# A change to a kernel

A Trainium2 kernel in raw Bass. Each change is traced through the code before it is run; then its result is given, and at the end why.

## The inputs

From the reference program:

~~~python
D_MODEL = 1024
BATCH = 1
SEQ = 256
DEPTH = 2
GRID_W = 64
CTX_LEN = 256
N_MIXERS = 2
N_MAMBA = (DEPTH + 1) // 2
N_HYENA = DEPTH // 2
DEEPNORM_ALPHA = (2 * DEPTH) ** 0.25
DEEPNORM_BETA = (8 * DEPTH) ** -0.25
LN_EPS = 1e-5
RMS_EPS = 1e-5
SSM_INNER = 2 * D_MODEL
SSM_HEAD_DIM = 64
SSM_HEADS = SSM_INNER // SSM_HEAD_DIM
SSM_GROUPS = 4
SSM_STATE = 128
SSM_CHUNK = 128
SSM_CONV = 3
SSM_CONV_DIM = SSM_INNER + 2 * SSM_GROUPS * SSM_STATE
SSM_IN_DIM = SSM_INNER + SSM_CONV_DIM + 2 * SSM_HEADS
HYENA_ORDER = 2
HYENA_SHORT = 3
HYENA_EMB = 33
HYENA_FF = 64
HYENA_INNER_MLPS = 2
HYENA_STEEP_DECAY = 0.3
HYENA_GENTLE_DECAY = 1.5
HYENA_TARGET = 1e-2
HYENA_NORM_EPS = 1e-6
PEER_HEADS = 8
PEER_NKEYS = 128
PEER_EXPERTS = PEER_NKEYS * PEER_NKEYS
PEER_DK = 256
PEER_TOPK = 16
PEER_BLOCK = 128
kernel_name = 'hybrid_ssd_hyena_peer_dit'
~~~

The reference program's inputs, by name, type and shape:

~~~text
x: float32 [1, 256, 1024]
c: float32 [1, 1024]
ctx: float32 [1, 256, 1024]
c_ctx: float32 [1024]
ada_w: float32 [2, 1024, 6144]
ada_b: float32 [2, 6144]
ln_g: float32 [2, 2, 1024]
ln_b: float32 [2, 2, 1024]
m_w_in: float32 [1, 1024, 5184]
m_conv_w: float32 [1, 3, 3, 3072]
m_conv_b: float32 [1, 3072]
m_a_log: float32 [1, 2, 32]
m_dt_bias: float32 [1, 2, 32]
m_d: float32 [1, 32]
m_norm_w: float32 [1, 2048]
m_w_out: float32 [1, 2048, 1024]
h_w_in: float32 [1, 1024, 3072]
h_conv_w: float32 [1, 3, 3072]
h_conv_b: float32 [1, 3072]
h_f_w1: float32 [1, 33, 64]
h_f_b1: float32 [1, 64]
h_f_w2: float32 [1, 2, 64, 64]
h_f_b2: float32 [1, 2, 64]
h_f_w3: float32 [1, 64, 4096]
h_freq: float32 [1, 64]
h_bias: float32 [1, 2, 1024]
h_w_out: float32 [1, 1024, 1024]
p_wq: float32 [2, 1024, 2048]
p_k1: float32 [2, 8, 128, 128]
p_k2: float32 [2, 8, 128, 128]
p_u: float32 [2, 16384, 1024]
p_v: float32 [2, 16384, 1024]
~~~

## The kernel

This version passes the check below. Parts that the changes do not touch are left out, as marked.

~~~python
import math
from contextlib import ExitStack
import concourse.bass as bass
from concourse import mybir
F32 = mybir.dt.float32
F32R = mybir.dt.float32r
U32 = mybir.dt.uint32
ACT = mybir.ActivationFunctionType
ALU = mybir.AluOpType
AX = mybir.AxisListType
P = 128
D = 1024
KD = D // P
T = 256
TT = T // P
GRID_W = 64
ROWS = T // GRID_W
DEPTH = 2
ALPHA = (2 * DEPTH) ** 0.25
EPS = 1e-5
INNER = 2 * D
# ... lines 22 to 29 left out
PARTS = 6
# ... lines 31 to 48 left out
PH = 8
NK = 128
TOPK = 16
# ... lines 52 to 55 left out
RING = 4
# ... lines 57 to 62 left out
HELD_ROWS = 22
PSTEPS = TT * PH
# ... lines 65 to 70 stand in the diff
V_HCW, V_HCB, V_HB, V_C, V_AB = 256, 328, 352, 368, 384
V_LAG = V_AB + DEPTH * ADA_TILES
# ... lines 73 to 78 left out
FC_WS, FC_WD, FC_W1, FC_COLS = 1536, 1664, 1792, 1920
# ... lines 80 to 86 left out
    def use(self, key, bank):
        assert key not in self.where, key
        self.where[key] = (bank, self.count[bank], 0)
        self.count[bank] += 1
# ... lines 91 to 93 left out
        for key, bank in uses:
# ... lines 95 to 99 left out
    def __call__(self, key, i=0):
# ... lines 101 to 105 left out
        self.blocks, self.done = [], []
# ... lines 107 to 114 left out
        self.sem, self.n = sem, 0
# ... lines 116 to 123 left out
def build_in(nc, A, out, ctx):
    sems = {}
    def sem(name):
        if name not in sems:
            sems[name] = ctx.enter_context(nc.semaphore(name))
        return sems[name]
# ... lines 130 to 133 left out
    xres = sb(ctx, "x_residual", [P, TT, D])
    wring = [sb(ctx, f"weight_block{s}", [P, 2048]) for s in range(RING)]
    lnb = sb(ctx, "ln_gain_bias", [P, 2, D])
    gate = [sb(ctx, f"gate{j}", [P, D]) for j in range(2)]
# ... lines 138 to 140 left out
    ada = [sb(ctx, f"modulation_columns{l}", [P, PARTS, KD]) for l in range(DEPTH)]
    ada_c = sb(ctx, "context_modulation_columns", [P, 2, KD])
    lnt = sb(ctx, "layer_norm_tmp", [P, 2, 512])
    small = sb(ctx, "layer_norm_small", [P, TT, 24])
    folded = sb(ctx, "folded_bias", [P, KD])
    banks = ctx.enter_context(nc.psum_tensor("bank", [P, 8, 512], F32))
    ps = [banks[:, b, :] for b in range(8)]
# ... lines 148 to 150 left out
    with ExitStack() as s:
# ... lines 152 to 180 left out
        with ExitStack() as x:
            sb(x, "first_x_tokens_", [P, 2, INNER])
            out_w = [sb(x, f"out_weights{j}", [P, 2, D]) for j in range(2)]
            uT = sb(x, "output_input_T", [P, TT, INNER // P, P])
            out_w += [sb(x, f"out_weights{j}", [P, 2, D]) for j in range(2, 6)]
    out_w = [bcT[:, :, :].rearrange("p a b -> p (a b)").rearrange("p (k c) -> p k c", k=2),
# ... lines 187 to 220 left out
    with ExitStack() as s:
        tT = sb(s, "t_T", [P, KD, T])
# ... lines 223 to 225 left out
        sc = sb(s, "scores", [P, PH, TT, 2, NK])
# ... lines 227 to 231 left out
        topv = sb(s, "top_values", [P, 2, TOPK])
        topi = sb(s, "top_indices", [P, 2, TOPK], U32)
# ... lines 234 to 237 left out
        pair = sb(s, "selected_pair", [P, 2, TOPK])
# ... lines 239 to 241 left out
        left = sb(s, "scores_left", [P, 2, NK])
# ... lines 243 to 249 left out
        fc = sb(s, "filter_constants", [P, 2 * D])
# ... lines 251 to 262 left out
    with ExitStack() as s:
# ... lines 264 to 275 left out
        hv = sb(s, "hyena_v_T", [P, KD, T])
# ... lines 277 to 284 left out
    def spectrum(o, i, c):
        if i == 4:
            return gate[2 * o][:, c]
        n = 4 * o + i
        return wring[n // 2][:, (n % 2) * D + c.start:(n % 2) * D + c.stop]
    plan = BankPlan()
    full = [sem(f"bank{b}_full") for b in range(8)]
    read = [sem(f"bank{b}_read") for b in range(8)]
    def plan_peer(l):
        work_, sums = (2, 0) if l else (0, 2)
        for t in range(TT):
            for j in range(2):
                plan.use(("tT", l, t, j), (4, 0)[t] + j)
        for c in range(2):
            plan.use(("q0", l, 0, c), 6 + c)
            plan.use(("sc0", l, 0, c), 2 + c)
        for r in range(1, PH):
            tiled = () if l or r not in BY_TILE else (0,)
            plan.use(("q1", l, 0) if r == 1 else ("q", l, r, *tiled), 3 if r == 1 else work_ + r % 2)
            plan.use(("sc1", l, 0) if r == 1 else ("sc", l, r, *tiled), 6 + r % 2)
            if l == 0 and r == 3:
                plan.use(("q1", l, 1), work_ + 1)
                plan.use(("sc1", l, 1), 7)
            if r == 2:
                plan.use(("q0", l, 1), work_)
                plan.use(("sc0", l, 1), 6)
# ... lines 311 to 387 left out
    for i, b in enumerate(HYENA_BLOCKS):
# ... lines 389 to 395 left out
        if i == 8:
            for h in range(2):
                plan.use(("gate", 1, 0, h), 2 + h)
    plan_inv(1, 0)
    plan_inv(1, 1)
    for h in range(2):
        plan.use(("gate", 1, 1, h), 2 + h)
    for j in range(4):
        plan.use(("hout", j), (6, 7, 0, 1)[j])
    plan_peer(1)
    weight_ring = Ring(wring, [sem(f"weight_block{s}_loaded") for s in range(RING)])
    query_rings = [Ring([w], [sem(f"query_block{b}_loaded")]) for b, w in ((4, late_scores), (5, fc), (6, silu_and_products))]
    hyena_ring = Ring(hring, [sem(f"hyena_weight_block{s}_loaded") for s in range(HYENA_RING)])
    def columns(name, b):
        return A[name][b].rearrange("p (k c) -> p k c", k=KD)
# ... lines 411 to 421 left out
    def stage(name, b0, aps, done, ring=weight_ring):
# ... lines 423 to 467 left out
    uv_loaded = [sem(f"expert_rows{j}_loaded") for j in range(UVR)]
# ... lines 469 to 472 left out
    def wait_read(eng, key, i=0):
        b, n = plan(key, i)
        eng.wait_ge(read[b], n + 1)
    def wait_full(eng, key, i=0):
        b, n = plan(key, i)
        eng.wait_ge(full[b], n + 1)
# ... lines 479 to 485 stand in the diff
        return [(k, PAIR) for k in range(0, TOPK - PAIR, PAIR)] + [(k, 1) for k in range(TOPK - PAIR, TOPK)]
# ... lines 487 to 497 left out
    def weights_lo(eng, tt, name, hi, lo, q):
        eng.wait_ge(sem("weights_hi"), SPLIT[name] + q + 1)
        j = q % len(hi)
        tt(lo[j][:, :, :], half_block(name, q), hi[j][:, :, :].bitcast(F32), ALU.subtract).then_inc(sem("weights_lo"), 1)
# ... lines 502 to 508 left out
    def _(sp):
# ... lines 510 to 514 left out
        def weights(n0, n1, ring=weight_ring):
            for n in range(n0, n1):
                if n >= len(ring.buffers):
                    sp.wait_ge(*ring.done[n - len(ring.buffers)])
                slot = ring.slot(n)[0]
                k = ring.blocks[n].shape[1]
                dst = ring.buffers[slot][:, :].rearrange("p (k c) -> p k c", k=k)
                sp.dma_start(dst, ring.blocks[n]).then_inc(ring.loaded[slot], 16)
        def at(*key):
            return place[key][1]
# ... lines 525 to 560 left out
        sp.dma_start(one_or_pair, A["scan_constants"][:, 0:P]).then_inc(sem("scan_constants_in"), 16)
        sp.dma_start(sums_rest[2 * HEADS:P, :], A["scan_constants"][2 * HEADS:P, P:]).then_inc(sem("scan_constants_in"), 16)
        sp.dma_start(xres[:], A["x"].rearrange("o (t p) d -> p (o t) d", p=P)).then_inc(sem("x_in"), 16)
# ... lines 564 to 568 left out
        for b in (4, 5):
            sp.dma_start(out_w[b], rows("m_out_blocks", b)).then_inc(sem(f"out_weights{b}_in"), 16)
        sp.wait_ge(sem("scan_mixed"), 1)
        for b in range(OUT_BLOCKS):
            if b not in (4, 5):
                sp.dma_start(out_w[b], rows("m_out_blocks", b)).then_inc(sem(f"out_weights{b}_in"), 16)
            if b + 3 < 8:
                weights(at("z", b + 2) + 1, at("z", b + 3) + 1)
        sp.wait_ge(sem("sine"), 3)
        sp.dma_start(hdram, hid[:, 0, :]).then_inc(sem("hidden_stored"), 16)
        weights(at("z", 7) + 1, at("ada1_rows", 6))
        def keys(l):
# ... lines 581 to 597 stand in the diff
            sp.dma_start(hidden[side * HY_FF:(side + 1) * HY_FF, :], hdram).then_inc(sem("filter_in"), 16)
        ln_row(0)
        def filter_piece(m):
# ... lines 601 to 607 left out
            sp.dma_start(w3, halves(A["filter_weights"][m])).then_inc(sem("filter_weights_in"), 16)
            if o == 0:
                sp.dma_start(delta, A["decay_rates"][h * 512:(h + 1) * 512].partition_broadcast(P).rearrange("p (r c) -> p r c", r=2)).then_inc(sem("decay_rates_in"), 16)
# ... lines 611 to 614 left out
        for j in range(HYENA_RING):
            sp.wait_ge(sem("combined"), n - UVR + 1 + j + 1)
# ... lines 617 to 642 left out
    def _(pe):
        mm = nc.tensor.matmul
        def begin(key, i=0):
            b, n = plan(key, i)
            pe.wait_ge(read[b], n)
            return b
# ... lines 649 to 755 left out
        for d in range(2):
            chunks = (0, 1, 2) if d == 0 else (1, 0, 3)
# ... lines 758 to 826 left out
        for j in range(8):
# ... lines 828 to 833 left out
                gate_rows(0, 0)
# ... lines 835 to 868 stand in the diff
                last.then_inc(full[b], 1)
        def first_queries(l, t, c, k0, k1):
            w = block_in(pe, place[("wq", l), 0])
            key = ("q0", l, t) if t else ("q0", l, t, c)
            b = begin(key) if (c == 0 or t == 0) and k0 == 0 else plan(key)[0]
            for k in range(k0, k1):
                if c == 0 and k % 4 == 0:
                    wait_read(pe, ("tT", l, t, k // 4))
                last = mm(ps[b][:, c * P:(c + 1) * P], w[:, k * BLK + c * P:k * BLK + (c + 1) * P], tT[:, k, t * P:(t + 1) * P],
                          start=(k == 0), stop=(k == KD - 1))
            if (c == 1 or t == 0) and k1 == KD:
                last.then_inc(full[b], 1)
        def first_half_scores(l, a):
            if a == 0:
                pe.wait_ge(sem("keys_in"), 16 * (l + 1))
            wait_read(pe, ("q0", l, 0, a))
            b = begin(("sc0", l, 0, a))
            mm(ps[b][:, a * P:(a + 1) * P], qT[0][:, a, 0:P], kT[:, PH * a, :], start=True, stop=True).then_inc(full[b], 1)
# ... lines 887 to 892 left out
        def second_queries(l, t, c, k0, k1):
# ... lines 894 to 898 left out
            if c == 1 and k1 == KD:
                last.then_inc(full[b], 1)
        def second_scores(l, t):
            wait_read(pe, ("q1", l, t))
            b = begin(("sc1", l, t))
# ... lines 904 to 911 stand in the diff
                last.then_inc(full[b], 1)
        def peer(l):
            def queries(r, c, k0, k1):
# ... lines 915 to 919 left out
                for k in range(k0, k1):
                    if r == (2 if l else 4) and c == 0 and k % 4 == 0:
                        wait_read(pe, ("tT", l, 1, k // 4))
# ... lines 923 to 949 left out
            def combine(s_, k):
# ... lines 951 to 953 left out
                for h in range(2):
                    key = ("peer_out", l, 2 * t + h)
# ... lines 956 to 969 left out
            def filter_products(m, second, k):
                if not second and k in (1, 8):
                    t = k // 8
                    if t == 0:
                        pe.wait_ge(sem("filter_weights_in"), 16 * (m + 1))
                        pe.wait_ge(sem("filter_in"), 48)
                    for side in range(2):
                        b = begin(("hflt", m, t, side))
                        f = slice(side * HY_FF, (side + 1) * HY_FF)
                        mm(ps[b][:, :], hidden[f, t * P:(t + 1) * P], w3[f, :, :], start=True, stop=True).then_inc(full[b], 1)
# ... lines 980 to 985 left out
                elif second and k in (1, 3, 7, 9, 11):
# ... lines 987 to 989 left out
                    for t in range(TT):
# ... lines 991 to 999 stand in the diff
                    token_rows(l, 1)
                late = BY_TILE[r - PH] if l == 0 and 0 <= r - PH < len(BY_TILE) else None
# ... lines 1002 to 1013 stand in the diff
                        if k == chunks[-1] + 2:
                            tile_scores(r, 0)
                    elif r < PH and k in chunks:
                        n = chunks.index(k)
# ... lines 1018 to 1033 left out
                        first_scores(l, 1)
                    if l == 0 and s_ == 3 and k == 2:
# ... lines 1036 to 1057 stand in the diff
            w = block_in(pe, place["hin", n])
            b = plan(("hu", n))[0] if t else begin(("hu", n))
# ... lines 1060 to 1133 left out
        signal_spectrum(1, 1, (0,))
        hyena_half(7, 1)
# ... lines 1136 to 1165 stand in the diff
        peer(1)
    @block.gpsimd
    def _(pool):
        def peer(l):
            for s_ in range(PSTEPS):
                for k in range(TOPK):
                    if s_ == 0 and k == 0:
                        pool.wait_ge(sem("first_experts_chosen"), l + 1)
                    elif k == (8 if s_ == 0 else 0):
                        pool.wait_ge(sem("experts_chosen"), l * PSTEPS + s_ + 1)
# ... lines 1176 to 1191 stand in the diff
        f = nc.scalar.activation
        def copy_out(key, out_, in_=None, func=ACT.Copy, **kw):
            b = wait_full(act, key)
            f(out_, ps[b][:, :] if in_ is None else in_(ps[b]), func, **kw).then_inc(read[b], 1)
# ... lines 1196 to 1212 left out
        def gate_copy(l, j):
            for h in range(2):
                copy_out(("gate", l, j, h), gate[j + l * j][:, h * 512:(h + 1) * 512])
# ... lines 1216 to 1245 left out
        for q in range(XBC_CT + 2):
# ... lines 1247 to 1267 left out
            if q < XBC_CT:
# ... lines 1269 to 1275 left out
                f(cacc[q % 3][:, c0:2 * T], ps[b][:, c0:2 * T], ACT.Identity, scale=conv_tap(q, 1, 1),
                  bias=vec[:, V_CB + ct:V_CB + ct + 1]).then_inc(read[b], 1)
# ... lines 1278 to 1337 left out
        def normed(g):
            for j in (2 * g, 2 * g + 1):
                b = wait_full(act, ("uT", j))
                for c in range(2):
                    ct = 2 * j + c
                    last = f(uT[:, :, ct, :], ps[b][:, c * T:(c + 1) * T].rearrange("p (t n) -> p t n", t=TT), ACT.Identity,
                             scale=vec[:, V_NW + ct:V_NW + ct + 1])
# ... lines 1345 to 1369 left out
        def ln_root(l, j, t):
            act.wait_ge(sem("ln_variance"), TT * (2 * l + j) + t + 1)
            f(small[:, t, 15:16], small[:, t, 14:15], ACT.Sqrt).then_inc(sem("ln_root"), 1)
        ln_root(0, 0, 0)
        def peer(l):
# ... lines 1375 to 1380 left out
            def copy_queries(r):
                if r == 2:
                    for a in range(2):
                        wait_full(act, ("sc0", l, 0, a))
                elif r > 2:
                    wait_full(act, ("sc1", l, 0) if r == 3 else tiled("sc", r - 2))
                if r == 4:
                    wait_full(act, ("sc0", l, 1))
# ... lines 1389 to 1394 left out
            def copy_scores(r):
# ... lines 1396 to 1398 left out
                copy_out(("sc", l, r), sc[:, r, :, :, :].rearrange("p t a k -> p t (a k)"), lambda b: b[:, :].rearrange("p (t c) -> p t c", t=TT))
            def copy_first_queries(t):
                wait_full(act, tiled("sc", 2))
# ... lines 1402 to 1409 stand in the diff
                if t:
                    wait_full(act, ("sc", l, PH - 1) if l else tiled("sc", 3))
                copy_out(("q1", l, t), qT[1][:, :, t * P:(t + 1) * P], lambda b: b[:, 0:2 * P].rearrange("p (a t) -> p a t", a=2))
            def copy_second_scores(t):
                copy_out(("sc1", l, t), sc[:, 1, t, :, :].rearrange("p a k -> p (a k)"), lambda b: b[:, 0:2 * NK])
            def gate_exp(s_):
                act.wait_ge(sem("gate_shifted"), l * PSTEPS + s_ + 1)
                f(gexp[:, s_, :], selv[:, s_, :], ACT.Exp, accum_out=gsum[:, s_, 0:1]).then_inc(sem("gate_exp"), 1)
# ... lines 1418 to 1421 left out
            def diagonals(s_, k0, width):
                act.wait_ge(sem("expert_weights"), turn(l, s_, k0) + 1)
                for k in range(k0, k0 + width):
# ... lines 1425 to 1427 left out
                    f(dg[n % DIAG][:, :], ident, ACT.Copy, scale=ew[:, s_, k:k + 1]).then_inc(sem("diagonal_ready"), 1)
            def lag_decay(m):
# ... lines 1430 to 1432 left out
                else:
                    wait_full(act, ("sc", l, PH - 1))
                for t in range(TT):
                    f(halves(dcy[t]), delta, ACT.Exp, scale=vec[:, V_LAG + t:V_LAG + t + 1]).then_inc(sem("lag_decay"), 1)
            def filter_squares(m):
# ... lines 1438 to 1440 left out
                else:
                    wait_full(act, ("sc", l, PH - 1))
                for side in range(2):
                    for t in range(TT):
                        last = f(sqr[:, 2 * side + t, :], sd[:, side, t, :], ACT.Square)
                last.then_inc(sem("filter_squares"), 1)
# ... lines 1447 to 1461 stand in the diff
                    diagonals(s_, k, width)
# ... lines 1463 to 1466 left out
                    if l == 0 and PH - 2 <= s_ < PH and k == 4:
                        wait_full(act, ("sc", l, s_))
# ... lines 1469 to 1471 left out
                    if s_ == 2 and k == 4:
# ... lines 1473 to 1483 stand in the diff
                    if l == 0 and s_ == 2 and k == 14:
                        copy_second_queries(1)
                    if s_ < PH and k == 10:
                        gate_exp(s_ + 1)
# ... lines 1488 to 1510 left out
        def hyena_block(i):
            n = HYENA_BLOCKS[i]
            b = wait_full(act, ("hu", n))
            for c in range(2):
                ct = 2 * n + c
                f(hyena_u(ct), ps[b][:, c * T:(c + 1) * T], ACT.Identity, scale=vec[:, V_HCW + 24 + ct:V_HCW + 24 + ct + 1],
                  bias=vec[:, V_HCB + ct:V_HCB + ct + 1])
# ... lines 1518 to 1531 left out
        gate_copy(1, 0)
        hyena_block(9)
        signal_tokens(1, 0)
        hyena_block(10)
# ... lines 1536 to 1542 stand in the diff
    def _(dve):
        step = Chain(sem("vector_steps"))
        V = nc.vector
        tt, ts, stt = V.tensor_tensor, V.tensor_scalar, V.scalar_tensor_tensor
        def after(n):
            dve.wait_ge(step.sem, n)
# ... lines 1549 to 1551 left out
        def modulation_dot(l, m, row=0):
            b, half_ = divmod(m - ADA_FIRST[l], 2)
            if l == 0 and b < FRONT_ROWS:
                dve.wait_ge(sem(f"front_rows{b}_in"), 16)
                weights_ = front_rows[b][:, half_, :]
            elif (l, b) == (1, HELD_ROWS):
                dve.wait_ge(sem("held_rows_in"), 32)
                weights_ = held_rows[half_]
            else:
                weights_ = block_in(dve, place[f"ada{l}_rows", b])[:, half_ * D:(half_ + 1) * D]
            if ada_dots_done[0] in (0, 2):
                for h in range(2):
                    wait_read(dve, ("c_row", row, h))
            if ada_dots_done[0]:
                dve.wait_ge(sem("modulation_rows_used"), ada_dots_done[0])
            o = ada_c if row else ada[l]
            stt(dotj[:, :], weights_, 1.0, c_rows[row], ALU.mult, ALU.mult,
                accum_out=o[:, m // KD, m % KD:m % KD + 1]).then_inc(sem("modulation_rows_used"), 1)
            ada_dots_done[0] += 1
# ... lines 1571 to 1574 left out
        def fold_gain(l, pair):
            o = KD * (2 * l + pair - 1)
            shift, scale = ada[l][:, 3 * pair, :], ada[l][:, 3 * pair + 1, :]
            after(step(tt(folded[:, :], scale, vec[:, V_LNB + o:V_LNB + o + KD], ALU.mult)))
            step(tt(shift, shift, folded[:, :], ALU.add))
            after(step(tt(scale, scale, vec[:, V_LNG + o:V_LNG + o + KD], ALU.mult)))
        def gate_diagonal(l, j):
            dve.wait_ge(sem("modulation_rows_used"), ada_dots_done[0])
            diagonals = gdiag[:, :] if l else diagonal0[j]
            if l and j:
# ... lines 1585 to 1592 stand in the diff
                    last = ts(dsts[:, k, t * P:(t + 1) * P], ps[b][:, c * P:(c + 1) * P], ada[l][:, 3 * pair + 1, k:k + 1],
                              ada[l][:, 3 * pair, k:k + 1], ALU.mult, ALU.add)
                last.then_inc(read[b], 1)
# ... lines 1596 to 1599 left out
        def sine_argument(j):
            b = wait_full(dve, ("hid", j))
            ts(hid[:, 1, :], ps[b][0:HY_FF, 0:T], fv[:, j:j + 1], fv[:, 3:4], ALU.add, ALU.mult).then_inc(read[b], 1)
# ... lines 1603 to 1611 left out
            ts(hid[:, 3, :], hid[:, 1, :], 3.1415925, -3.1415925, ALU.min, ALU.max).then_inc(sem("sine_argument"), 1)
# ... lines 1613 to 1619 left out
        bias = vec[:, V_AB:V_AB + 2 * KD].rearrange("p (n k) -> p n k", n=2)
# ... lines 1621 to 1858 left out
        def ln_stats(l, j, t, keys):
            if t == 0:
                if l + j == 0:
                    dve.wait_ge(sem("x_in"), 16)
# ... lines 1863 to 1878 stand in the diff
        def ln_part(l, h):
            b = wait_full(dve, ("peer_out", l, h))
            c = slice(h * 512, (h + 1) * 512)
            tt(lnt[:, h, :], ps[b][:, :], gate[1 + l][:, c], ALU.mult).then_inc(read[b], 1)
# ... lines 1883 to 1885 left out
        def ln_variance(l):
            after(step(V.bn_aggr(small[:, 0, 12:14], small[:, 0, 0:12])))
            ts(small[:, 0, 14:15], small[:, 0, 13:14], EPS, None, ALU.add).then_inc(sem("ln_variance"), 1)
# ... lines 1889 to 1894 left out
        def ln_norm(l, j, t):
# ... lines 1896 to 1902 stand in the diff
            after(n)
            tt(xres[:, t, :], xres[:, t, :], lnb[:, 1, :], ALU.add).then_inc(sem("norms_applied"), 1)
            dve.wait_ge(sem("norms_applied"), TT * (2 * l + j) + t + 1)
        def ln_last(t):
            ln_rows(1, 1)
            n = step(stt(xres[:, t, :], xres[:, t, :], small[:, t, 12:13], lnb[:, 0, :], ALU.subtract, ALU.mult))
            dve.wait_ge(sem("ln_root"), TT * 3 + t + 1)
            m = step(V.reciprocal(small[:, t, 16:17], small[:, t, 15:16]))
            after(m)
            for h in range(2):
                c = slice(h * 512, (h + 1) * 512)
                stt(xres[:, t, c], xres[:, t, c], small[:, t, 16:17], lnb[:, 1, c], ALU.mult, ALU.add).then_inc(sem("out_halves"), 1)
        for m in range(5 * KD, 6 * KD):
# ... lines 1916 to 1927 stand in the diff
                    after(n)
                    step(V.max_index(idx[:, 0:8], val[:, 0:8], src))
                    n = step(V.match_replace(rest, val[:, 0:8], src, LOWEST))
                else:
                    n = step(V.max(val[:, 8:16], rest))
                    after(n)
                    n = step(V.max_index(idx[:, 8:16], val[:, 8:16], rest))
                return n
            def choose(s_, piece):
                t, r = divmod(s_, PH)
                if piece == 0:
                    wait_read(dve, (f"sc{r}", l, t) if r <= 1 else ("sc", l, r, t) if l == 0 and r in BY_TILE else ("sc", l, r))
# ... lines 1940 to 1952 left out
                elif piece == 6:
# ... lines 1954 to 1959 left out
                    ts(selv[:, s_, :], selv[:, s_, :], gsum[:, s_, 1:2], None, ALU.subtract).then_inc(sem("gate_shifted"), 1)
# ... lines 1961 to 1964 left out
                else:
# ... lines 1966 to 1968 left out
                    n = step(V.tensor_reduce(pair[:, :, :], pick[:, :, :, :], AX.X, ALU.add))
                    after(n)
# ... lines 1971 to 1981 stand in the diff
                    c, each = slice(8 * h, 8 * h + 8), pick[:, h, :, :]
                    step(ts(posr[:, 0, c], seli[:, c], 4, None, ALU.logical_shift_right))
                    n = step(ts(posr[:, 1, c], seli[:, c], 15, None, ALU.bitwise_and))
# ... lines 1985 to 1988 left out
                    if h:
                        after(n0)
                        ts(selv[:, 0, :], selv[:, 0, :], gsum[:, 0, 1:2], None, ALU.subtract).then_inc(sem("gate_shifted"), 1)
# ... lines 1992 to 1998 left out
                    stt(chosen[:, 0, c], pair[:, h, 0:8], float(NK), pair[:, h, 8:16], ALU.mult, ALU.add).then_inc(
# ... lines 2000 to 2003 left out
                dve.wait_ge(sem("gate_exp"), l * PSTEPS + s_ + 1)
# ... lines 2005 to 2010 left out
            def filter_sides(m, t):
# ... lines 2012 to 2023 left out
                tt(sd[:, 1, t, :], lnt[:, 0, :], lnt[:, 1, :], ALU.subtract).then_inc(sem("filter_sides"), 1)
            def filter_norm(m):
                b = wait_full(dve, ("hnorm", m))
                ts(rsn, halves(ps[b]), HY_EPS, None, ALU.add).then_inc(read[b], 1)
# ... lines 2028 to 2030 left out
            def filter_spectrum(m, i):
                h, o = divmod(m, 2)
                b = wait_full(dve, ("hspec", m, i))
                tt(halves(spectrum(o, i, slice(h * 512, (h + 1) * 512))), halves(ps[b]), rsn, ALU.mult).then_inc(read[b], 1)
            def filters(m, second, k):
# ... lines 2036 to 2039 left out
                elif second and k in (2, 4):
                    filter_reciprocal(m, k // 2 - 1)
                if second and k >= 6 and k % PAIR == 0:
                    filter_spectrum(m, (k - 6) // 2)
# ... lines 2044 to 2053 stand in the diff
                    for h in range(2):
                        wait_full(dve, ("tn", l, t, h))
# ... lines 2056 to 2058 left out
                for k, width in turns(s_):
                    for j in range(width):
# ... lines 2061 to 2063 left out
                            dve.wait_ge(sem("dots_done"), n)
                        stt(prod[:, :], uv[slot][:, 0:D], 1.0, rows_t, ALU.mult, ALU.mult,
# ... lines 2066 to 2072 stand in the diff
                            choose(1, 2 * (n - 1) + piece)
                    elif s_ == 1 and n < 4:
                        for piece in range(2):
                            choose(2, 2 * n + piece)
# ... lines 2077 to 2080 left out
                    elif s_ == PH - 1:
                        for piece in range(2):
                            choose(s_ + 2, 2 * (n - 4) + piece)
# ... lines 2084 to 2090 stand in the diff
                    if l == 0 and s_ == PSTEPS - 2 and k == 2:
                        for part in range(2):
                            modulation_bias(1, part)
                        fold_gain(1, 0)
                    if s_ == PH and k == 2:
                        for h in range(2):
                            wait_read(dve, ("gate", l, 1, h))
# ... lines 2098 to 2242 left out
def shape_constants(np):
# ... lines 2244 to 2252 left out
    pair = np.arange(P // 2)[:, None]
# ... lines 2254 to 2321 left out
~~~

## The check

Each version is built for the chip and then run in the instruction-level simulator with its race detector on. The run must end, and the outputs must be finite and agree with the reference within bounds. A version can fail by a data race, a semaphore race, a deadlock, NaN or inf, wrong values, a read of memory that it has not written, or a refusal by the build. The simulator fills memory that was never written with NaN and refuses most reads of bytes that still belong to an earlier tile.

## Change 1, to the kernel above

~~~diff
--- before.py
+++ after.py
@@ -65,6 +65,8 @@
 UNITS = PSTEPS * TOPK
 PAIR = 2
 UVR = 8
+FIRST_SLOT = (0, UVR - 2)
+LATE_DOTS = 2
 DIAG = 8
 LOWEST = -3.0e38
 V_CW, V_CB, V_NW = 0, 216, 240
@@ -479,7 +481,7 @@
         return b
     def unit(l, s_, k):
         n = l * UNITS + s_ * TOPK + k
-        return n, n % UVR, 16 * (n // UVR + 1)
+        return n, (n + FIRST_SLOT[l]) % UVR, 16 * (n // UVR + 1)
     def turns(s_):
         if s_ < PSTEPS - 1:
             return [(k, PAIR) for k in range(0, TOPK, PAIR)]
@@ -581,17 +583,19 @@
             sp.dma_start(kT[:, :, :], A["p_keys_T"][l].rearrange("p (r k) -> p r k", r=NROW)).then_inc(sem("keys_in"), 16)
         wait_full(sp, ("uT", 7))
         keys(0)
-        weights(at("ada1_rows", 6), at(("wq", 0), 3) + 1)
+        weights(at("ada1_rows", 6), at(("wq", 0), 2) + 1)
         for h in range(2):
             wait_full(sp, ("gate", 0, 1, h))
         weights(0, 1, query_rings[0])
+        wait_full(sp, ("mout", 1))
+        sp.dma_start(fc[:, 0:FC_COLS], A["filter_constants"]).then_inc(sem("filter_in"), 16)
+        weights(at(("wq", 0), 3), at(("wq", 0), 3) + 1)
         wait_read(sp, ("mout", 0))
         sp.wait_ge(sem("hidden_stored"), 16)
+        sp.wait_ge(*weight_ring.done[at("ada1_rows", 7)])
         for h in range(2):
             src = columns("wq_blocks0", HALVED)
             sp.dma_start(query_half(h), src[:, 4 * h:4 * h + 4, :]).then_inc(sem("query_halves_in"), 16)
-        wait_full(sp, ("mout", 1))
-        sp.dma_start(fc[:, 0:FC_COLS], A["filter_constants"]).then_inc(sem("filter_in"), 16)
         weights(at(("wq", 0), HALVED + 1), at(("wq", 0), 7) + 1)
         wait_full(sp, ("q", 0, HALVED))
         for side in range(2):
@@ -835,34 +839,35 @@
             if j in (4, 6):
                 normed_transposes(j // 2 - 2)
         normed_transposes(2)
-        def mixer_out(t, k0, k1):
-            for k in range(k0, k1):
-                if t == 0:
+        out_steps = [(k, h) for k in range(INNER // P) for h in range(2)]
+        out_steps_first = out_steps[:-6] + [(k, h) for h in range(2) for k in range(INNER // P - 3, INNER // P)]
+        def mixer_out(t, steps):
+            for k, h in steps:
+                if t == 0 and h == 0:
                     wait_read(pe, ("uT", k // 2))
                     pe.wait_ge(sem(f"out_weights{k // 2}_in"), 16)
-                for h in range(2):
-                    b = begin(("mout", 2 * t + h)) if k == 0 else plan(("mout", 2 * t + h))[0]
-                    last = mm(ps[b][:, :], uT[:, t, k, :], out_w[k // 2][:, k % 2, h * 512:(h + 1) * 512],
-                              start=(k == 0), stop=(k == INNER // P - 1))
-                    if k == INNER // P - 1:
-                        last.then_inc(full[b], 1)
-                if t and k % 2 and k < INNER // P - 1:
+                b = begin(("mout", 2 * t + h)) if k == 0 else plan(("mout", 2 * t + h))[0]
+                last = mm(ps[b][:, :], uT[:, t, k, :], out_w[k // 2][:, k % 2, h * 512:(h + 1) * 512],
+                          start=(k == 0), stop=(k == INNER // P - 1))
+                if k == INNER // P - 1:
+                    last.then_inc(full[b], 1)
+                elif t and k % 2 and h:
                     last.then_inc(sem("out_weights_used"), 1)
-        mixer_out(0, 0, 6)
+        mixer_out(0, out_steps_first[0:12])
         normed_transposes(3)
-        mixer_out(0, 6, 13)
+        mixer_out(0, out_steps_first[12:26])
         gate_rows(0, 1)
-        mixer_out(0, 13, INNER // P)
+        mixer_out(0, out_steps_first[26:])
         def hyena_transposes(t):
-            pe.wait_ge(sem("layer_norms_done"), TT + t + 1)
+            pe.wait_ge(sem("layer_norms_done"), t + 1)
             for j in range(2):
                 b = begin(("hhT", t, j))
                 for c in range(4):
                     last = nc.tensor.transpose(ps[b][:, c * P:(c + 1) * P], xres[:, t, (4 * j + c) * P:(4 * j + c + 1) * P], ident)
                 last.then_inc(full[b], 1)
         def tile_transposes(l, t):
-            pe.wait_ge(sem("layer_norms_done"), TT * 2 * l + t + 1)
             for j in range(2):
+                pe.wait_ge(sem("norm_halves"), 2 * (TT * l + t) + j + 1)
                 b = begin(("tT", l, t, j))
                 for c in range(4):
                     last = nc.tensor.transpose(ps[b][:, c * P:(c + 1) * P], xres[:, t, (4 * j + c) * P:(4 * j + c + 1) * P], ident)
@@ -904,8 +909,8 @@
             for a in range(2):
                 last = mm(ps[b][:, a * P:(a + 1) * P], qT[1][:, a, t * P:(t + 1) * P], kT[:, PH * a + 1, :], start=True, stop=True)
             last.then_inc(full[b], 1)
-        def token_rows(l, t):
-            for h in range(2):
+        def token_rows(l, t, halves_=(0, 1)):
+            for h in halves_:
                 b = begin(("tn", l, t, h))
                 for c in range(4):
                     last = nc.tensor.transpose(ps[b][:, c * P:(c + 1) * P], tT[:, 4 * h + c, t * P:(t + 1) * P], ident)
@@ -991,9 +996,6 @@
                         last = mm(ps[b][:, :], fc[:, col + t * step_:col + t * step_ + P], sd[:, side, t, :],
                                   start=(t == 0), stop=(t == 1))
                     last.then_inc(full[b], 1)
-            if l:
-                token_rows(1, 0)
-                tile_transposes(l, 1)
             for s_ in range(PSTEPS):
                 r = s_ + 2
                 if r == PH:
@@ -1002,12 +1004,12 @@
                 for k in range(TOPK):
                     if l == 0 and s_ == PSTEPS - 1 and k == 12:
                         hyena_transposes(0)
-                    if l == 0 and s_ == 0 and k == 2:
-                        tile_transposes(0, 1)
+                    if s_ == 0 and k == (4, 2)[l]:
+                        tile_transposes(l, 1)
                     combine(s_, k)
                     if l == 0 and s_ >= PH:
                         filter_products((s_ - PH) // 2, s_ % 2, k)
-                    chunks = ((4, 6, 8, 10), (2, 5, 8, 11))[l] if s_ == 0 else (0, 1, 2, 3)
+                    chunks = (4, 6, 8, 10) if s_ == 0 else (0, 1, 2, 3)
                     if l == 0 and r in BY_TILE:
                         if k == chunks[0] or k == chunks[2]:
                             tile_queries(r, 0, int(k == chunks[2]))
@@ -1036,22 +1038,24 @@
                         second_scores(l, 1)
                     if s_ in (PH - 2, PH - 1) and k == 8:
                         ln_broadcast(s_ - PH + 2)
-        mixer_out(1, 0, 2)
-        tile_transposes(0, 0)
-        mixer_out(1, 2, 4)
-        first_queries(0, 0, 0, 0, KD)
-        first_queries(0, 0, 1, 0, 4)
-        first_half_scores(0, 0)
-        first_queries(0, 0, 1, 4, KD)
-        mixer_out(1, 4, 5)
-        first_half_scores(0, 1)
-        token_rows(0, 0)
-        mixer_out(1, 5, 8)
+        def first_head(l, out_, steps):
+            out_(1, steps[0:4])
+            tile_transposes(l, 0)
+            out_(1, steps[4:5])
+            first_queries(l, 0, 0, 0, KD)
+            first_queries(l, 0, 1, 0, 4)
+            first_half_scores(l, 0)
+            first_queries(l, 0, 1, 4, KD)
+            token_rows(l, 0, (0,))
+            first_half_scores(l, 1)
+            token_rows(l, 0, (1,))
+        first_head(0, mixer_out, out_steps)
+        mixer_out(1, out_steps[5:16])
         for c in range(2):
             second_queries(0, 0, c, 0, KD)
-        mixer_out(1, 8, 10)
+        mixer_out(1, out_steps[16:20])
         second_scores(0, 0)
-        mixer_out(1, 10, INNER // P)
+        mixer_out(1, out_steps[20:])
         peer(0)
         phase_end(pe, 1)
         def hyena_tile(n, t):
@@ -1136,30 +1140,23 @@
         signal_spectrum(1, 1, (1,))
         inverse(1, 0)
         inverse(1, 1)
-        def hyena_out(t, k0, k1):
-            for k in range(k0, k1):
-                if t == 0:
+        hyena_steps = [(k, h) for k in range(KD) for h in range(2)]
+        hyena_steps_first = hyena_steps[:-6] + [(k, h) for h in range(2) for k in range(KD - 3, KD)]
+        def hyena_out(t, steps):
+            for k, h in steps:
+                if t == 0 and h == 0:
                     pe.wait_ge(sem("order_done"), 8 + k + 1)
                 w = block_in(pe, place["hout", k // 2])
-                for h in range(2):
-                    key = ("hout", 2 * t + h)
-                    b = begin(key) if k == 0 else plan(key)[0]
-                    last = mm(ps[b][:, :], hv[:, k, t * P:(t + 1) * P], w[:, (k % 2) * D + h * 512:(k % 2) * D + (h + 1) * 512],
-                              start=(k == 0), stop=(k == KD - 1))
-                    if k == KD - 1:
-                        last.then_inc(full[b], 1)
-        hyena_out(0, 0, KD)
-        hyena_out(1, 0, 2)
+                key = ("hout", 2 * t + h)
+                b = begin(key) if k == 0 else plan(key)[0]
+                last = mm(ps[b][:, :], hv[:, k, t * P:(t + 1) * P], w[:, (k % 2) * D + h * 512:(k % 2) * D + (h + 1) * 512],
+                          start=(k == 0), stop=(k == KD - 1))
+                if k == KD - 1:
+                    last.then_inc(full[b], 1)
+        hyena_out(0, hyena_steps_first)
+        first_head(1, hyena_out, hyena_steps)
+        hyena_out(1, hyena_steps[5:])
         gate_rows(1, 1)
-        tile_transposes(1, 0)
-        hyena_out(1, 2, 4)
-        first_queries(1, 0, 0, 0, KD)
-        first_queries(1, 0, 1, 0, 4)
-        first_half_scores(1, 0)
-        first_queries(1, 0, 1, 4, KD)
-        hyena_out(1, 4, 5)
-        first_half_scores(1, 1)
-        hyena_out(1, 5, KD)
         for c in range(2):
             second_queries(1, 0, c, 0, KD)
         second_scores(1, 0)
@@ -1176,16 +1173,17 @@
                     n, slot, _ = unit(l, s_, k)
                     if n >= UVR:
                         pool.wait_ge(sem("combined"), n - UVR + 1)
+                        if n == UNITS + UVR - FIRST_SLOT[1]:
+                            wait_full(pool, ("hout", 3))
                     elif n < UVR - 2:
                         pool.wait_ge(sem("out_weights_used"), n + 2)
-                    else:
+                    elif n < UVR:
                         wait_full(pool, ("mout", 3))
                     pool.indirect_dma_start(uv[slot][:, :], None, A[f"p_uv{l}"],
                                             bass.IndirectOffsetOnAxis(ap=chosen[:, s_, k:k + 1], axis=0)).then_inc(uv_loaded[slot], 16)
         pool.memset(ones_row, 1.0).then_inc(sem("ones_row_set"), 1)
         peer(0)
         phase_end(pool, 1)
-        wait_full(pool, ("hout", 3))
         peer(1)
     @block.scalar
     def _(act):
@@ -1402,8 +1400,6 @@
                 copy_out(("q0", l, t), qT[0][:, :, t * P:(t + 1) * P], lambda b: b[:, 0:2 * P].rearrange("p (a t) -> p a t", a=2))
             def copy_first_half(a):
                 copy_out(("q0", l, 0, a), qT[0][:, a, 0:P], lambda b: b[:, a * P:(a + 1) * P])
-            def copy_first_half_scores(a):
-                copy_out(("sc0", l, 0, a), sc[:, 0, 0, a, :], lambda b: b[:, a * P:(a + 1) * P])
             def copy_first_scores(t):
                 copy_out(("sc0", l, t), sc[:, 0, t, :, :].rearrange("p a k -> p (a k)"), lambda b: b[:, 0:2 * NK])
             def copy_second_queries(t):
@@ -1447,15 +1443,20 @@
             def norm_root(m):
                 wait_read(act, ("hnorm", m))
                 f(rsn, rsn, ACT.Sqrt).then_inc(sem("norm_root"), 1)
+            def modulate_half(t, j):
+                b = wait_full(act, ("tT", l, t, j))
+                for c in range(4):
+                    k = 4 * j + c
+                    last = f(tT[:, k, t * P:(t + 1) * P], ps[b][:, c * P:(c + 1) * P], ACT.Identity, scale=ada[l][:, 4, k:k + 1], bias=ada[l][:, 3, k:k + 1])
+                last.then_inc(read[b], 1)
+            modulate_half(0, 1)
             copy_first_half(0)
-            copy_first_half_scores(0)
             copy_first_half(1)
-            copy_first_half_scores(1)
+            gate_exp(0)
+            if l:
+                gate_copy(1, 1)
             copy_second_queries(0)
             copy_second_scores(0)
-            gate_exp(0)
-            if l:
-                ln_root(l, 0, 1)
             for s_ in range(PSTEPS):
                 for k, width in turns(s_):
                     gelu(s_, k, width)
@@ -1473,11 +1474,14 @@
                         copy_first_scores(1)
                     if l == 0 and s_ == 3 and k == 4:
                         copy_second_scores(1)
-                    if l == 0 and s_ == 0 and k == 2:
-                        ln_root(0, 0, 1)
-                    if s_ + 2 < PH and k == (10 + 2 * l if s_ == 0 else 4):
+                    if s_ == 0 and k == (2, 0)[l]:
+                        ln_root(l, 0, 1)
+                    if s_ == 0 and k == (4, 2)[l]:
+                        for j in range(2):
+                            modulate_half(1, j)
+                    if s_ + 2 < PH and k == (10 if s_ == 0 else 4):
                         copy_queries(s_ + 2)
-                    if s_ + 2 < PH and k == (12 + 2 * l if s_ == 0 else 6):
+                    if s_ + 2 < PH and k == (12 if s_ == 0 else 6):
                         copy_scores(s_ + 2)
                     if s_ == 1 and k == 14:
                         copy_first_queries(1)
@@ -1536,7 +1540,6 @@
         signal_tokens(1, 1)
         hyena_block(11)
         ln_root(1, 0, 0)
-        gate_copy(1, 1)
         peer(1)
         ln_root(1, 1, 1)
     @block.vector
@@ -1585,8 +1588,8 @@
                 wait_full(dve, ("gate", 1, 0, 1))
             tt(diagonals.rearrange("p (k c) -> p k c", k=KD), ident.unsqueeze(1).to_broadcast([P, KD, P]),
                ada[l][:, GATES[j], :].unsqueeze(2).to_broadcast([P, KD, P]), ALU.mult).then_inc(sem("gate_diagonals"), 1)
-        def modulate_tile(key, dsts, l, pair, t):
-            for j in range(2):
+        def modulate_tile(key, dsts, l, pair, t, banks_=(0, 1)):
+            for j in banks_:
                 b = wait_full(dve, key + (t, j))
                 for c in range(4):
                     k = 4 * j + c
@@ -1863,16 +1866,21 @@
                 for h in range(2):
                     wait_read(dve, ("gate", l, j, h))
             gates = gate[j + l * j]
-            for h in range(2):
+            def gated(h):
                 b = wait_full(dve, keys[2 * t + h])
                 tt(lnt[:, h, :], ps[b][:, :], gates[:, h * 512:(h + 1) * 512], ALU.mult).then_inc(read[b], 1)
-            for h in range(2):
+            def added(h):
                 wait_read(dve, keys[2 * t + h])
                 x = xres[:, t, h * 512:(h + 1) * 512]
-                n = step(stt(x, x, ALPHA, lnt[:, h, :], ALU.mult, ALU.add))
-                after(n)
-                n = step(V.bn_stats(small[:, t, 6 * h:6 * h + 6], x))
-            after(n)
+                after(step(stt(x, x, ALPHA, lnt[:, h, :], ALU.mult, ALU.add)))
+                return step(V.bn_stats(small[:, t, 6 * h:6 * h + 6], x))
+            gated(0)
+            if t == 0:
+                added(0)
+            gated(1)
+            if t:
+                added(0)
+            after(added(1))
             n = step(V.bn_aggr(small[:, t, 12:14], small[:, t, 0:12]))
             after(n)
             ts(small[:, t, 14:15], small[:, t, 13:14], EPS, None, ALU.add).then_inc(sem("ln_variance"), 1)
@@ -1896,7 +1904,12 @@
             dve.wait_ge(sem("ln_root"), TT * (2 * l + j) + t + 1)
             m = step(V.reciprocal(small[:, t, 16:17], small[:, t, 15:16]))
             after(m)
-            ts(xres[:, t, :], xres[:, t, :], small[:, t, 12:13], small[:, t, 16:17], ALU.subtract, ALU.mult).then_inc(sem("layer_norms_done"), 1)
+            if j:
+                ts(xres[:, t, :], xres[:, t, :], small[:, t, 12:13], small[:, t, 16:17], ALU.subtract, ALU.mult).then_inc(sem("layer_norms_done"), 1)
+            else:
+                for h in range(2):
+                    x = xres[:, t, h * 512:(h + 1) * 512]
+                    ts(x, x, small[:, t, 12:13], small[:, t, 16:17], ALU.subtract, ALU.mult).then_inc(sem("norm_halves"), 1)
         def ln_apply(l, j, t):
             ln_rows(l, j)
             n = step(tt(xres[:, t, :], xres[:, t, :], lnb[:, 0, :], ALU.mult))
@@ -1916,12 +1929,15 @@
             modulation_dot(0, m)
         modulation_bias(0, 5)
         gate_diagonal(0, 1)
-        for m in range(KD, 2 * KD):
+        for m in range(KD, 2 * KD - LATE_DOTS):
             modulation_dot(1, m)
         ln_stats(0, 0, 0, [("mout", j) for j in range(4)])
         ln_norm(0, 0, 0)
         def peer(l, keys):
-            modulate_tile(("tT", l), tT, l, 1, 0)
+            modulate_tile(("tT", l), tT, l, 1, 0, (0,))
+            if l == 0:
+                for m in range(2 * KD - LATE_DOTS, 2 * KD):
+                    modulation_dot(1, m)
             def best(val, idx, src, rest, second):
                 if not second:
                     n = step(V.max(val[:, 0:8], src))
@@ -1971,11 +1987,14 @@
                     stt(chosen[:, s_, :], pair[:, 0, :], float(NK), pair[:, 1, :], ALU.mult, ALU.add).then_inc(sem("experts_chosen"), 1)
                     dve.wait_ge(sem("experts_chosen"), l * PSTEPS + s_ + 1)
             def choose_first():
-                for piece in (0, 2, 1, 3):
-                    a = piece % 2
-                    if piece < 2:
-                        wait_read(dve, ("sc0", l, 0, a))
-                    after(best(topv[:, a, :], topi[:, a, :], sc[:, 0, 0, a, :], left[:, a, :], piece >= 2))
+                for a in range(2):
+                    b = wait_full(dve, ("sc0", l, 0, a))
+                    scored = ps[b][:, a * P:(a + 1) * P]
+                    after(step(V.max(topv[:, a, 0:8], scored)))
+                    step(V.max_index(topi[:, a, 0:8], topv[:, a, 0:8], scored))
+                    V.match_replace(left[:, a, :], topv[:, a, 0:8], scored, LOWEST).then_inc(read[b], 1)
+                    wait_read(dve, ("sc0", l, 0, a))
+                    after(best(topv[:, a, :], topi[:, a, :], None, left[:, a, :], True))
                 choose(0, 4)
                 for h in range(2):
                     after(best(selv[:, 0, :], seli[:, :], cand[:, :], cand_left[:, :], h == 1))
@@ -2044,10 +2063,7 @@
             def second_tile():
                 ln_stats(l, 0, 1, keys)
                 ln_norm(l, 0, 1)
-                modulate_tile(("tT", l), tT, l, 1, 1)
             choose_first()
-            if l:
-                second_tile()
             for s_ in range(PSTEPS):
                 t = s_ // PH
                 if s_ % PH == 0:
@@ -2066,7 +2082,7 @@
                             accum_out=dots[:, s_, k + j:k + j + 1]).then_inc(sem("dots_done"), 1)
                     n = k // PAIR
                     if l == 0 and s_ == 0 and n < 5:
-                        for piece in ((0, 1), (2, 3), (4,), (5,), (6, 7))[n]:
+                        for piece in ((0, 1), (2, 3, 4, 5), (6, 7), (), ())[n]:
                             choose(1, piece)
                     elif l and s_ == 0 and 1 <= n < 5:
                         for piece in range(2):
@@ -2084,7 +2100,7 @@
                     elif s_ >= PH and s_ + 2 < PSTEPS:
                         choose(s_ + 2, n)
                     weigh_experts(s_, k, width)
-                    if l == 0 and s_ == 0 and k == 2:
+                    if s_ == 0 and k == (2, 0)[l]:
                         second_tile()
                     if s_ in (3, 4) and k == 2:
                         ln_apply(l, 0, s_ - 3)
~~~

### Trace

**1. Hunks in diff order.**
- Constants: `FIRST_SLOT = (0, 6)` and `LATE_DOTS = 2`.
- `unit`: expert slot becomes `(n + FIRST_SLOT[l]) % UVR`.
- SP: `filter_constants` and weight block wq0/3 move; a wait on the ring release of `ada1_rows` 7 is added.
- PE `mixer_out`: driven by a list of (k, h) steps; the last six steps of tile 0 are regrouped by h.
- `hyena_transposes` waits `layer_norms_done` >= t+1; `tile_transposes` waits `norm_halves`.
- `token_rows` takes halves; `token_rows(1, 0)` and `tile_transposes(1, 1)` leave the head of `peer(1)`.
- New `first_head(l, out_, steps)` serves both layers; `gate_rows(1, 1)` now follows it and `hyena_out`.
- Pool: the `hout` 3 wait moves to n == 258.
- ACT: `modulate_half` is new, the two first-half score copies go, `gate_copy(1, 1)` moves into `peer`.
- DVE: `modulate_tile` by bank, `ln_stats` regrouped, `ln_norm` by halves, two dots late, `choose_first` reads PSUM, `second_tile` no longer modulates.

**2. Expert slots.** UNITS = 16*16 = 256. For l=1, k=0: n=256, slot 262 % 8 = 6, threshold 16*33. Layer 0 used each slot 32 times, so the 33rd load gives 528. n=257 takes slot 7, and n=258 takes slot 0, where the pool performs `wait_full(pool, ("hout", 3))`. n=264 returns to slot 6 after `combined` >= 257, which is unit 256 retired. The numbers agree.

**3. `mixer_out`.** `out_steps` has 32 entries. `out_steps_first` keeps 26 (k 0..12), then (13,0),(14,0),(15,0),(13,1),(14,1),(15,1). The slices 0:12, 12:26 and 26: cover it all. The h=0 steps carry the `uT` and weight waits ahead of their h=1 partners. For t=1, `out_weights_used` rises at k=1,3,...,13 with h=1, seven times. The pool's largest wait is n+2 = 7 at n=5, so that count is met.

**4. Norm semaphores.** Does `layer_norms_done` still reach its waits? `ln_norm` now raises it only for j=1, so tile t of (0,1) gives t+1, which `hyena_transposes` asks for. `norm_halves` rises twice per tile with j=0: l=0 gives 1..4, l=1 gives 5..8. `2 * (TT * l + t) + j + 1` for l=1, t=0, j=0 is 5. Both match.

**5. `ln_stats`.** `added(h)` waits for `gated(h)` through `wait_read`, then for its own `stt`. `after(added(1))` waits on the chain count, which includes both `bn_stats`. `bn_aggr` therefore reads complete bytes.

**6. ACT modulation.** Does ACT read `ada[l]` before DVE finishes it? ACT waits for the transposed bank to be full. PE waited on `norm_halves`, raised by DVE after the norm. `fold_gain` ends with `after(step(...))`; its call for pair 1 is among the lines left out. Tile 0 splits into DVE bank j=0 and ACT bank j=1, each raising `read` once, so the counts stay one per use.

**7. `choose_first`.** `V.max`, `max_index` and `match_replace` each take one PSUM tensor, `scored`, next to SBUF operands; the skill's PSUM page allows at most one tensor input from PSUM for VectorE. `read[b]` rises once, on `match_replace`, replacing the removed ACT copy's increment. `wait_read` then orders the read of `left`. `best(..., None, left, True)` takes the second branch, which does not use `src`. No further use of `sc[:, 0, 0]` is printed.

**8. Late dots and SP.** SP waits on `weight_ring.done[at("ada1_rows", 7)]`, which hangs on DVE dots after `modulate_tile(..., (0,))`. That needs PE's first transposes, which need mixer weights and `norm_halves` only. The first query block was queued earlier, by `weights(at("ada1_rows", 6), at(("wq", 0), 2) + 1)`. No cycle shows in the printed lines.

**9. First head, layer 0.** PE runs tT banks 4 and 5, q0 banks 6 and 7, sc0 banks 2 and 3. `token_rows(0, 0, (0,))` now precedes `first_half_scores(0, 1)`. The banks of `tn` are left out, so its order against sc0 cannot be settled here.

**10. First head, layer 1, against the bank plan.** The plan code is not in the diff. Its order is `plan_inv(1, 0)`, `plan_inv(1, 1)`, then

`plan.use(("gate", 1, 1, h), 2 + h)`

then the four `hout` uses on banks 6, 7, 0, 1, then `plan_peer(1)`, which has `plan.use(("sc0", l, 0, c), 2 + c)`.

`use` stores `self.count[bank]` and increments it. Let the gate on bank 2 get number g. Then `("sc0", 1, 0, 0)` on the same bank gets at least g+1. Bank 3 has the same relation for h=1 and c=1.

`begin` does `pe.wait_ge(read[b], n)`. For sc0 this asks `read[2] >= g+1`, meaning that the gate(1,1,0) use has been filled and read.

**11. Who provides that read?** The read comes from ACT: `gate_copy(1, 1)` calls `copy_out(("gate", 1, 1, h), ...)`, which waits for the bank to be full and then raises `read[b]`. The fill comes from PE's `gate_rows(1, 1)`. Before the change PE issued `gate_rows(1, 1)` ahead of `tile_transposes(1, 0)` and the scores, agreeing with the plan. Now the order on PE is

`first_head(1, hyena_out, hyena_steps)`, `hyena_out(1, hyena_steps[5:])`, `gate_rows(1, 1)`.

Inside `first_head`, `first_half_scores(1, 0)` executes `begin(("sc0", l, 0, a))`. At that moment `read[2]` can be at most g, since use g has not been filled. PE's stream stops at this wait, and `gate_rows(1, 1)` stands behind it on the same stream.

**12. Can another engine raise `read[2]`?** All earlier uses of bank 2 are counted within g. ACT performs `modulate_half(0, 1)`, two `copy_first_half` calls, then `gate_exp(0)`, which waits for `gate_shifted`. For this `gate_exp(0)`, DVE raises that only in `choose_first`, after `wait_full(dve, ("sc0", 1, 0, 0))`, which PE has not issued. ACT's `gate_copy(1, 1)` comes after `gate_exp(0)` and would also need PE's fill. So PE waits for ACT, ACT for DVE, and DVE for PE. PE alone is already stuck on an instruction of its own behind the wait.

**13. Remaining places.** In `peer(1)`, `tile_transposes(1, 1)` at k=2 lies after the stop and is never reached.

**14. Weighing.** The layer 0 changes balance as far as they are printed; the place of `tn` in the plan is unseen. The layer 1 stop is certain on every schedule: bank 2 was planned gate first, sc0 second, and PE now issues sc0 first. The forecast is a hang at `first_half_scores(1, 0)`, with no earlier fault established.

Verdict before the run: it deadlocks (chance of passing: 4 in 100).

### Result

The version deadlocked.

~~~text
DeadlockException: Deadlock detected!
simulate(): machine quiescent with 48 timeline(s) still parked — deadlock:
  core 0 I-13518: parked on SemWait { wait: SyncWait { sync_type: semaphore, id: 102, ant_name: Some("bank2_full"), wait_mode: sem_ge_imm, wait_value: Some(31), wait_reg: None }, receive_overhead_ns: 7 }
  core 0 I-324: parked on SemWait { wait: SyncWait { sync_type: semaphore, id: 102, ant_name: Some("bank2_full"), wait_mode: sem_ge_imm, wait_value: Some(33), wait_reg: None }, receive_overhead_ns: 0 }
  core 0 I-3682: parked on SemWait { wait: SyncWait { sync_type: semaphore, id: 110, ant_name: Some("bank2_read"), wait_mode: sem_ge_imm, wait_value: Some(30), wait_reg: None }, receive_overhead_ns: 29 }
[cut]
~~~

## Trying a fix

Steps 10 to 12 found it: `bank2_read` at 30 fits `begin` for sc0, `bank2_full` at 31 its reader. The plan must place the gate after sc0. Likely the same slip: `combine(0, 0)` claims bank 0 before `tile_transposes(1, 1)`, planned first. The message is cut.

~~~diff
--- before.py
+++ after.py
@@ -301,4 +301,6 @@
             plan.use(("q0", l, 0, c), 6 + c)
             plan.use(("sc0", l, 0, c), 2 + c)
+            if l:
+                plan.use(("gate", 1, 1, c), 2 + c)
         for r in range(1, PH):
             tiled = () if l or r not in BY_TILE else (0,)
@@ -401,6 +403,4 @@
     plan_inv(1, 0)
     plan_inv(1, 1)
-    for h in range(2):
-        plan.use(("gate", 1, 1, h), 2 + h)
     for j in range(4):
         plan.use(("hout", j), (6, 7, 0, 1)[j])
@@ -1005,5 +1005,5 @@
                     if l == 0 and s_ == PSTEPS - 1 and k == 12:
                         hyena_transposes(0)
-                    if s_ == 0 and k == (4, 2)[l]:
+                    if s_ == 0 and k == (4, 0)[l]:
                         tile_transposes(l, 1)
                     combine(s_, k)
~~~

Banks 2 and 3 now go sc0, gate, then the queries, as PE issues them, and `gate_copy(1, 1)` can stay behind `gate_exp(0)`. The layer 1 transposes precede the first `combine`; DVE's `second_tile` at k=0 and ACT's `modulate_half` at k=2 need no combined unit, so PE's earlier wait should close no cycle. The left-out banks of `tn` and `peer_out`, and memory shared by expert slots 6 and 7, remain the risk. A pass is more likely than not. Chance of passing: 66 in 100.

The patched version passed the check.

The run confirms that the patched version ends and agrees with the reference; it was not run on a chip. The plan edit cures the bank order. Moving `tile_transposes(1, 1)` from k=2 to k=0 rests on a guess at the left-out lines of `combine` and at the bank of `peer_out`. No run tested it alone, and it puts the layer 1 transposes back ahead of the first `combine`, where the passing kernel had them.

## Why change 1 failed

`BankPlan.use` numbers the uses of a bank in planning order, and `begin` waits for `read[b]` to reach that number, so PE has to issue the uses of one bank in the order of the plan. The passing kernel was protected by issuing `gate_rows(1, 1)` before the scores on PE and `gate_copy(1, 1)` before `peer(1)` on ACT.

A chip would hang too: ACT's increment of `read[2]` needs a fill that stands behind the wait on PE's own stream, and the Trainium skill's hang page names unsatisfiable semaphore waits as a cause.

The trace in hindsight. The forecast was right, by the right cause; steps 10 and 11 decided it.

Step 12 is false in "ACT for DVE". ACT does not reach `gate_exp(0)`: `copy_first_half(1)` needs `("q0", 1, 0, 1)`, whose last part, `first_queries(l, 0, 1, 4, KD)`, PE issues after the blocked `first_half_scores(l, 0)`. ACT therefore waits for PE. The verdict stands, since PE's own order suffices.

The numbers in steps 2, 3 and 4 recount correctly. Step 8's "only" is too strong: `tile_transposes` also calls `begin`, which waits for the earlier uses of its bank to be read. Step 9's doubt over `tn` stays open in print. Step 13 did not weigh the new place of `tile_transposes(1, 1)`, behind the first two `combine` calls, against the bank plan. The patched version moves it ahead of them; whether the old place would have hung next was not run.

To carry over. When a change reorders issues on one engine under a planned bank numbering, compare the new issue order of every bank's uses with the order of the `plan.use` calls, in each layer separately.
